# A change to a kernel

A Trainium2 kernel in raw Bass. Each change is traced through the code before it is run; then its result is given, and at the end why.

## The inputs

From the reference program:

~~~python
D_MODEL = 1024
BATCH = 1
SEQ = 512
DEPTH = 2
DEC_BATCH = 8
DEC_SEQ = 1
PAST_LEN = 256
PAGE_SIZE = 128
N_SUB = 3
POOL_WINDOWS = (2, 4, 8, 16)
POOL_GROUPS = 4
POOL_GROUP_DIM = D_MODEL // 16
POOL_WIDTH = POOL_GROUPS * POOL_GROUP_DIM
POOL_STATE = max(POOL_WINDOWS) - 1
HGRN_HEADS = 4
HGRN_K = 128
HGRN_V = D_MODEL // 16
HGRN_F_WIDTH = HGRN_HEADS * HGRN_K
HGRN_I_WIDTH = HGRN_HEADS * HGRN_V
HGRN_CHUNK = 64
F_FLOOR = 1e-30
N_HEADS = 8
N_KV_HEADS = 2
HEAD_DIM = 64
GROUP = N_HEADS // N_KV_HEADS
ATTN_WIDTH = N_HEADS * HEAD_DIM
KV_WIDTH = N_KV_HEADS * HEAD_DIM
IDX_HEADS = 4
IDX_DIM = 64
TOPK_MAX = 256
Q_BLOCK = 128
ROPE_THETA = 10000.0
ATTN_SCALE = HEAD_DIM ** -0.5
IDX_SCALE = (IDX_DIM * IDX_HEADS) ** -0.5
NEG_BIG = -1e30
N_BRANCH = 3
D_FF = 2816
EPS = 1e-6
IN_WIDTH = sum(IN_SPLITS)
kernel_name = 'hybrid_pool_hgrn2_dsa_macaron_step'
~~~

The reference program's inputs, by name, type and shape:

~~~text
x_prompt: float32 [1, 512, 1024]
x_sample: float32 [8, 1, 1024]
c_prompt: float32 [1, 1024]
c_sample: float32 [8, 1024]
cache_k: float32 [2, 20, 128, 2, 64]
cache_v: float32 [2, 20, 128, 2, 64]
cache_ki: float32 [2, 20, 128, 64]
page_table: int32 [8, 2]
state_pool: float32 [2, 8, 15, 256]
state_hgrn: float32 [2, 8, 4, 128, 64]
ada_w: float32 [2, 1024, 9216]
ada_b: float32 [2, 9216]
norm_g: float32 [2, 3, 1024]
ffn_wg: float32 [2, 2, 1024, 2816]
ffn_wu: float32 [2, 2, 1024, 2816]
ffn_wd: float32 [2, 2, 2816, 1024]
w_in: float32 [2, 1024, 5956]
pool_w: float32 [2, 4, 64, 64]
pool_scale: float32 [2, 256]
hgrn_lb: float32 [2, 512]
hgrn_onorm: float32 [2, 64]
q_norm: float32 [2, 64]
k_norm: float32 [2, 64]
w_ba: float32 [2, 256, 1024]
w_bb: float32 [2, 256, 1024]
w_bc: float32 [2, 512, 1024]
w_out: float32 [2, 1024, 1024]
~~~

## The kernel

This version passes the check below. Parts that the changes do not touch are left out, as marked.

~~~python
import numpy as np
import concourse.bass as bass
from concourse import mybir
from contextlib import ExitStack
F32 = mybir.dt.float32
F32R = mybir.dt.float32r
U32 = mybir.dt.uint32
I32 = mybir.dt.int32
ACT = mybir.ActivationFunctionType
ALU = mybir.AluOpType
AX = mybir.AxisListType
P = 128
DEPTH = 2
D_MODEL = 1024
KT = D_MODEL // P
SEQ = 512
NB = 8
COLS = SEQ + NB
HALF = COLS // 2
TT = SEQ // P
# ... lines 21 to 27 left out
HH, HK, HV = 4, 128, 64
HIW = HH * HV
NH, NKV, HD = 8, 2, 64
# ... lines 31 to 44 left out
SPLIT_PIECE = 512
SLOT = 2048
ROT = 15
# ... lines 48 to 75 left out
STREAM = [("up00", 12, 1), ("down00", 8, 1), ("up01", 10, 1), ("down01", 8, 1),
          ("mix", 12, 1), ("ga0", 4, 2), ("q0", 2, 1), ("ga1", 4, 2), ("q1", 2, 1), ("gc", 4, 2), ("pc", 2, 2),
# ... lines 78 to 83 left out
    _loads += _n // 2 * _pieces
LAYER_STREAM, LAYER_LOADS = _at, _loads
COLUMNS = {"q0": SLOT // 2, "q1": SLOT // 2}
for _name, _, _ in STREAM:
# ... lines 88 to 93 stand in the diff
for _name in MIX:
    MIX_UNIT[_name] = _at
    _at += {"H": 4, "t": 2}.get(_name[0], 3)
MIX_UNIT["turn"] = _at
# ... lines 98 to 119 left out
def fill_place(i):
    for stage, first, per in (("q0", 0, 2), ("ga1", 4, 4), ("q1", 20, 2), ("gc", 24, 4)):
        if first <= i < first + per * STREAM_SLOTS[stage]:
            return (stage,) + divmod(i - first, per)
# ... lines 124 to 128 left out
        stage, slot, place = fill_place(i)
# ... lines 130 to 149 left out
    if stage[0] in "qp":
# ... lines 151 to 180 left out
    for sub, steps in ADA_GAPS.items():
# ... lines 182 to 192 left out
    pieces, at = [], 0
# ... lines 194 to 227 left out
        for hd in range(HH):
# ... lines 229 to 292 left out
def build(nc, d):
    ctx = ExitStack()
    with ctx:
        cursor = [16512]
        def sb(name, shape, dt=F32, at=None):
            size = 4 * int(np.prod(shape[1:]))
            if at is None:
                at = cursor[0]
                cursor[0] += -(-size // 32) * 32
            assert at + size <= 229368, (name, at + size)
            return nc.alloc_sbuf_tensor_at(name, list(shape), dt, offset=at)
        x_at = cursor[0]
        x = sb("x", [P, KT, COLS])
        h_hi_at = cursor[0]
        h_hi = sb("h_hi", [P, KT, SEQ + P], F32R)
        h_lo_at = cursor[0]
        h_lo = sb("h_lo", [P, KT, SEQ + P], F32R)
        raw = [sb(f"raw{j}", [P, SLOT]) for j in range(2)]
        w_hi = [sb(f"w_hi{j}", [P, SLOT], F32R) for j in range(2)]
        w_lo = [sb(f"w_lo{j}", [P, SLOT], F32R) for j in range(2)]
        ada_row = sb("ada_row", [P, ADA_COLS])
        mod = [sb(f"mod{j}", [P, 24, CC]) for j in range(N_SUB)]
        ada_select = sb("ada_select", [P, ADA_CHUNKS, CC])
        ada_b = sb("ada_b", [P, DEPTH * N_SUB, 24])
        norm_g = sb("norm_g", [P, DEPTH * N_SUB, KT])
        cond = sb("cond", [P, KT, CC])
        ident = sb("ident", [P, P])
        ones = sb("ones", [P, P])
        lb = sb("lb", [P, DEPTH, HH])
        lb_rest = sb("lb_rest", [P, DEPTH, HH])
        lb_tmp = sb("lb_tmp", [P, 4, HH])
        onorm = sb("onorm", [P, DEPTH, HV])
        pool_scale = sb("pool_scale", [P, DEPTH, 2])
        col_select = sb("col_select", [P, 2 * NB - 1])
        spread_idx = sb("spread_idx", [NB, NB, IDXH])
        spread_heads = sb("spread_heads", [NB, NB * NH])
        gather_heads = sb("gather_heads", [NB * NH, NB])
        page_ids = sb("page_ids", [1, NB * PAGES], I32)
# ... lines 331 to 336 stand in the diff
        mid_hi = area("mid_hi", [P, UP[0], COLS], 0, F32R)
        mid_lo = area("mid_lo", [P, UP[0], COLS], 24960, F32R)
        silu_g = area("silu_g", [P, 2, HALF], 49920)
        ada_ring = [area(f"ada_ring{j}", [P, ADA_CHUNKS, ADA_COLS], 58560 + 4096 * j) for j in range(ADA_RING)]
# ... lines 341 to 344 left out
        ada_low = sb("ada_low", [P, KT, SEQ + P], at=h_lo_at)
        ada_high = sb("ada_high", [P, KT, SEQ + P], at=h_hi_at)
        sq = area("sq", [P, COLS], 54400)
        sq_sum = area("sq_sum", [P, COLS], 56480)
# ... lines 349 to 355 stand in the diff
        gamma = area("gamma", [P, 2, HD], 6720)
        rope = area("rope", [P, TT + 1, 2, HD], 12480)
        rot_ms = area("rot_ms", [P, 4, TT + 1, ROT], 15040)
        hq = [area(f"hq{j}", [P, COLS], 16640 + 2080 * j) for j in range(2)]
# ... lines 360 to 367 left out
        vals = area("vals", [P, TT + 1, NKV * HD], 33280)
# ... lines 369 to 372 left out
        pool_u = area("pool_u", [P, TT + 1, 256], 44512)
# ... lines 374 to 379 left out
        rot = area("rot", [P, TT + 1, ROT, HD], 44512)
# ... lines 381 to 384 left out
        h_i = area("h_i", [P, TT + 1, HIW], 63712)
        h_g = area("h_g", [P, TT + 1, HIW], 68832)
# ... lines 387 to 445 left out
        bank = [ctx.enter_context(nc.psum_tensor(f"bank{b}", [P, 512], F32)) for b in range(8)]
# ... lines 447 to 453 left out
        w_loaded = [sem(f"w_loaded{j}") for j in range(2)]
# ... lines 455 to 462 left out
        main_full = sem("main_full")
# ... lines 464 to 529 left out
        def main_unit(l, stage, n=0):
# ... lines 531 to 536 left out
        def wait_main(eng, unit):
            eng.wait_ge(main_full, unit + 1)
# ... lines 539 to 545 left out
        def main_use(l, stage, r=0):
            return (LAYER_MAIN * l + MAIN0[stage]) // 4 + r
        def slot_use(l, stage, r=0):
            return (LAYER_STREAM * l + STREAM0[stage]) // 2 + r
        def slot_loads(l, stage, r=0):
            return 16 * (LAYER_LOADS * l + LOADS0[stage] + PIECES[stage] * (r + 1))
        def mix_unit(l, name, n=0):
            return main_unit(l, "mix", MIX_UNIT[name] + n)
        def partial_unit(l, n, hf):
            return main_unit(l, "q1" if n >= 4 else "q0", 4 * (n % 4) + 2 * hf)
        def wait_unit_taken(eng, unit):
            eng.wait_ge(main_taken[unit % 4], unit // 4 + 1 + PRIMED)
        class Chain:
# ... lines 559 to 564 left out
            def note(self, ins):
                ins.then_inc(self.sem, 1)
                self.n += 1
            def after(self, open_):
                self.eng.wait_ge(self.sem, self.n + self.extra - open_)
# ... lines 570 to 605 left out
        def rotate(chain_, step, xs, tmp, table):
# ... lines 607 to 614 left out
            elif step == 2:
                chain_.link(v.tensor_tensor(xs, xs, over_rows(0, slice(0, HD)), ALU.mult))
            elif step == 3:
# ... lines 618 to 620 left out
        def _(sp):
            sp.dma_start(cond[:], d["cond"]).then_inc(cond_loaded, 16)
            def load_ada(n):
                kind, i = ada_buffer(n)
                sub, part, k = n // KT // ADA_PARTS, n // KT % ADA_PARTS, n % KT
                if ada_previous(n) is not None:
                    sp.wait_ge(ada_used, ada_previous(n) + 1)
                for half_, first, at, count in ada_pieces(n):
# ... lines 629 to 634 left out
                    sp.dma_start(dst, d["ada"][sub * ADA_SLOTS + half_ * KT + k, :, first:first + count])\
                      .then_inc(ada_loaded[ada_semaphore(n)], 16)
            for k in range(2):
                sp.dma_start(x[:, 4 * k:4 * k + 4, :], d["x"][:, 4 * k:4 * k + 4, :]).then_inc(x_loaded, 16)
            for n in range(10):
                load_ada(n)
            def load_w(l, stage, r, j):
                use = slot_use(l, stage, r)
                sp.wait_ge(w_split[j], use + PRIMED)
                n = COLUMNS[stage]
                sp.dma_start(raw[j][:, 0:n],
                             d["w"][bass.ds(l * LAYER_SLOTS + SLOT0[stage] + 2 * r + j, 1), :, 0:n]
                             .rearrange("o p n -> p (o n)")).then_inc(w_loaded[j], 16)
# ... lines 648 to 657 stand in the diff
                                 d["w"][l * LAYER_SLOTS + GATE_SOURCE[source], :, at * KT * P:(at + 1) * KT * P])                      .then_inc(w_loaded[j], 16)
            def load_yab(l, stage, slot):
                j, first = slot % 2, 2 * (stage == "q1")
                sp.wait_ge(w_split[j], slot_use(l, stage, slot // 2) + PRIMED)
                sp.dma_start(raw[j][:, 0:KT * P].rearrange("p (t n) -> p t n", t=2),
                             d["w"][l * LAYER_SLOTS + BRANCH_SOURCE[first + slot]]
                             .rearrange("p (t n) -> p t n", t=2)[:, :, 0:KT * P // 2]).then_inc(w_loaded[j], 16)
            def load_yc(l, slot):
                j = slot % 2
                sp.wait_ge(w_split[j], slot_use(l, "pc", slot // 2) + PRIMED)
                for i in range(2):
                    sp.dma_start(raw[j][:, i * KT * P:(i + 1) * KT * P].rearrange("p (t n) -> p t n", t=2),
                                 d["w"][l * LAYER_SLOTS + BRANCH_SOURCE[2 * slot + i]]
                                 .rearrange("p (t n) -> p t n", t=2)[:, :, KT * P // 2:]).then_inc(w_loaded[j], 16)
# ... lines 672 to 675 left out
            sp.wait_ge(const_loaded, 16 * 12)
            pages = [sp.value_load(page_ids[0:1, n:n + 1], min_val=0, max_val=d["cache_k"].shape[1] - 1)
                     for n in range(NB * PAGES)]
            def load_pages(l, dst, src, loaded):
                for n, page in enumerate(pages):
                    sp.dma_start(dst[:, n // PAGES, n % PAGES, :],
                                 src[l, bass.ds(page, 1)].rearrange("o p n -> p (o n)")).then_inc(loaded, 16)
            def load_ffn(l, stage, first=0):
                if not any(key[:2] == (l, stage) for key in ADA_LOAD):
                    with sp.Fori(first // 2, STREAM_SLOTS[stage] // 2) as r:
# ... lines 686 to 688 left out
                for slot in range(STREAM_SLOTS[stage]):
                    if slot >= first:
                        load_w(l, stage, slot // 2, slot % 2)
                    if (l, stage, slot) == (0, "up10", 3):
                        wait_main(sp, main_unit(l, "out", 15))
                    if slot == 2 and any(n in ADA_SPREAD for n in ADA_LOAD.get((l, stage, slot), ())):
                        wait_main(sp, main_unit(l, stage.replace("down", "up"), 4 * UP[1] - 1))
                    for n in ADA_LOAD.get((l, stage, slot), ()):
                        load_ada(n)
            for l in range(DEPTH):
# ... lines 699 to 713 left out
                for slot in range(4):
                    load_gates(l, "gc", slot, ((2, 2 * slot), (2, 2 * slot + 1)))
                    if slot == 0:
                        sp.wait_ge(logits_full, STEPS * l + 4)
                        load_pages(l, ki_page, d["cache_ki"], ki_loaded)
                sp.wait_ge(rotT_copied, l + 1)
                sp.wait_ge(logits_full, STEPS * (l + 1))
# ... lines 721 to 725 left out
                sp.wait_ge(mrg_lo_ready, 2 * KT * (l + 1))
# ... lines 727 to 730 left out
            sp.wait_ge(x_updated, x_updates(DEPTH * N_SUB))
            for k in range(2):
                sp.dma_start(d["y"][:, 4 * k:4 * k + 4, :], x[:, 4 * k:4 * k + 4, :]).then_inc(stored, 16)
            sp.wait_ge(pool_stored, 48 * DEPTH)
            sp.wait_ge(kv_stored, 48 * DEPTH)
            sp.wait_ge(hgrn_p_stored, 16 * DEPTH)
            sp.wait_ge(hgrn_s_stored, 16 * DEPTH)
            sp.wait_ge(stored, 32)
        @block.gpsimd
        def _(pool):
# ... lines 741 to 744 left out
            pool.memset(h_hi[:, :, COLS:].bitcast(F32), 0.0).then_inc(setup_done, 1)
            pool.memset(h_lo[:, :, COLS:].bitcast(F32), 0.0).then_inc(setup_done, 1)
            def split(l, stage, r, j):
                n = COLUMNS[stage]
                pool.wait_ge(head_split[j], slot_use(l, stage, r) + 1)
                for first in range(0, n, SPLIT_PIECE):
                    cols = slice(first, min(n, first + SPLIT_PIECE))
# ... lines 752 to 793 left out
        def _(act):
            steps = Chain(act, scalar_step)
# ... lines 796 to 808 left out
            s.activation(cond[:], cond[:], ACT.Silu).then_inc(cond_ready, 1)
            act.wait_ge(lb_exp, 1)
            s.activation(lb_tmp[:, 0:2, :], lb_tmp[:, 0:2, :], ACT.Exp).then_inc(lb_exp, 1)
            def head(l, stage, r, j, filled):
                act.wait_ge(w_loaded[j], slot_loads(l, stage, r))
                if filled is not None:
                    act.wait_ge(main_full, filled)
                n = COLUMNS[stage]
                s.copy(w_hi[j][:, 0:n], raw[j][:, 0:n]).then_inc(head_split[j], 1)
# ... lines 818 to 864 left out
            def norm(sub):
# ... lines 866 to 877 left out
                for k in range(KT):
                    act.wait_ge(scaled_ready, 9 * sub + (k + 2 if k else 1))
                    if sub == 0:
                        s.copy(h_hi[:, k, 0:SEQ], scaled[:, k, :]).then_inc(h_hi_ready, 1)
                    else:
                        s.activation(h_hi[:, k, 0:SEQ], scaled[:, k, :], ACT.Identity,
                                     bias=md[:, k, 0:1]).then_inc(h_hi_ready, 1)
                    if k == 0:
                        act.wait_ge(scaled_ready, 9 * sub + 2)
                        s.copy(h_hi[:, :, SEQ:COLS], h_s[:]).then_inc(h_hi_ready, 1)
                    if sub == 0 and 1 <= k <= 4:
                        act.wait_ge(w_loaded[1], slot_loads(0, "up00"))
                        cols = slice((k - 1) * SPLIT_PIECE, k * SPLIT_PIECE)
                        last = s.copy(w_hi[1][:, cols], raw[1][:, cols])
# ... lines 892 to 900 left out
            def mixer_loads(l):
# ... lines 902 to 905 left out
                load_sp(gamma[:], d["gamma"][l, 0:ROT:NH].partition_broadcast(P)).then_inc(rope_loaded, 16)
                load_sp(rope[:], d["rope"]).then_inc(rope_loaded, 16)
                load_sp(levels[:], d["levels"][:, 0:MASKED]).then_inc(levels_loaded, 16)
            squares_of = {"aq0": 1, "aq1": 2, "kv": 3}
            heads_of = {"kv": slice(8, 10), "aq0": slice(0, 8, 2), "aq1": slice(1, 8, 2), "iq": slice(10, 14)}
# ... lines 911 to 920 stand in the diff
                    s.copy(h_i[:, tl, :], src).then_inc(done, 1)
                elif name == "hg":
                    s.activation(h_g[:, tl, :], src, ACT.Silu).then_inc(done, 1)
                elif name == "kv":
                    s.copy(rot[:, tl, 8:10, :].rearrange("p t h n -> p t (h n)"), src[:, :, 0:P])
                    s.copy(vals[:, tl, :], src[:, :, P:2 * P]).then_inc(done, 1)
                else:
                    s.copy(rot[:, tl, heads_of[name], :], src.rearrange("p t (h n) -> p t h n", n=HD)).then_inc(done, 1)
                if u == 2:
                    head_after(l, "mix", MIX.index(name))
                if u == 2 and name in squares_of:
                    rows = 2 if name == "kv" else 4
                    act.wait_ge(rot_reduced, 4 * l + squares_of[name] - 1)
                    wait_unit_taken(act, unit)
                    s.activation(rot_sq[:, :, 0:rows, :], rot[:, :, heads_of[name], :], ACT.Square).then_inc(rot_squared, 1)
            def thin_units(l):
                s.copy(thin[:, COLS:], h_hi[0:HD + IDXH, 0, COLS:].bitcast(F32))
                for hf in range(2):
                    unit = mix_unit(l, "thin", hf)
                    wait_main(act, unit)
                    s.copy(thin[:, half(hf)], bank[unit % 4][0:HD + IDXH, 0:HALF]).then_inc(main_taken[unit % 4], 1)
                head_after(l, "mix", MIX.index("thin"))
            def thin_turned(l):
                unit = mix_unit(l, "turn")
                wait_main(act, unit)
                src = bank[unit % 4][:, 0:(TT + 1) * (HD + IDXH)].rearrange("p (t n) -> p t n", t=TT + 1)
                s.copy(rot[:, :, 14, :], src[:, :, 0:HD])
                s.copy(wi[:], src[:, :, HD:HD + IDXH]).then_inc(main_taken[unit % 4], 1)
                wait_unit_taken(act, unit)
# ... lines 950 to 956 stand in the diff
                              d["state_pool"][l].rearrange("(b j) c -> b j c", j=POOL_STATE)[:, 1:, :])\
                   .then_inc(pool_stored, 16)
            def pool_sums(l):
                for c in range(2):
                    src, done = wait_side(act, l, "pooled", c)
                    s.copy(pooled[:, c, 0:SEQ], src[:, :]).then_inc(done, 1)
                src, done = wait_side(act, l, "pooled", 2)
                s.copy(pooled[:, :, SEQ:COLS], src[:, 0:2 * NB].rearrange("p (c n) -> p c n", c=2)).then_inc(done, 1)
# ... lines 965 to 970 left out
            def projection(l, hd, b):
                which, hf = divmod(b, 2)
                unit = mix_unit(l, f"H{hd}", b)
                wait_main(act, unit)
                if which == 0:
                    s.copy(hq[hd % 2][:, half(hf)], bank[unit % 4][:, 0:HALF]).then_inc(main_taken[unit % 4], 1)
# ... lines 977 to 980 left out
                if hf == 1:
                    head_after(l, "mix", MIX.index(f"H{hd}"))
            def wide_level(l, hd, h):
# ... lines 984 to 986 left out
                for s0 in range(0, P, 2 * h):
                    last = s.copy(att[s0:s0 + h, :, s0 + h:s0 + 2 * h], sv[s0:s0 + h, :, s0 + h:s0 + 2 * h])
                last.then_inc(done, 1)
            def outputs(l, hd):
                src, done = wait_side(act, l, "o", hd)
                s.copy(h_o[:, 0:TT, hd, :], src[:, 0:TT * HV].rearrange("p (c n) -> p c n", c=TT)).then_inc(done, 1)
            def turned_keys(l, hd):
                src, done = wait_side(act, l, "kbT", hd)
                s.copy(kbT[:], src[:, :].rearrange("p (c n) -> p c n", c=TT)).then_inc(done, 1)
            def hgrn(l):
# ... lines 997 to 999 left out
                for u in range(3):
                    token_unit(l, "hi", u)
                for b in range(4):
                    projection(l, 0, b)
                pool_sums(l)
# ... lines 1005 to 1010 stand in the diff
                    for u in range(3):
                        token_unit(l, name, u)
                    if hd + 1 < HH:
# ... lines 1014 to 1019 left out
                    else:
# ... lines 1021 to 1023 left out
                        token_unit(l, "hg", 0)
                        wide_level(l, hd, 64)
                    turned_keys(l, hd)
                token_unit(l, "hg", 1)
                token_unit(l, "hg", 2)
# ... lines 1029 to 1032 left out
            def gate_group(l, stage, slot, group):
                unit = main_unit(l, stage, 4 * slot + group)
                a, hf = divmod(group, 2)
# ... lines 1036 to 1047 left out
            def first_gates(l):
# ... lines 1049 to 1057 left out
                s.copy(h_o[0:NB, TT, :, :].rearrange("p h v -> p (h v)"), src[0:NB, 0:HIW]).then_inc(done, 1)
# ... lines 1059 to 1063 left out
                act.dma_start(d["k_out"][l], rot[:, :, 8:10, :].rearrange("p t h n -> p t (h n)")).then_inc(kv_stored, 16)
                act.dma_start(d["ki_out"][l], rot[:, :, 14, :]).then_inc(kv_stored, 16)
                act.dma_start(d["v_out"][l], vals[:]).then_inc(kv_stored, 16)
# ... lines 1067 to 1080 left out
                for c in range(3):
                    src, _ = wait_side(act, l, "ybT", c)
                    if c < 2:
                        s.copy(yab_hi[:, 2 + c, 0:SEQ], src[:, :]).then_inc(y_hi_ready, 1)
# ... lines 1085 to 1126 left out
            def values(l, k):
                unit = main_unit(l, "values", k)
                wait_main(act, unit)
                tiles, cols = values_cols(k)
                s.copy(yc_hi[:, tiles, cols], bank[unit % 4][:, 0:2 * P].rearrange("p (c n) -> p c n", c=2))\
                 .then_inc(y_hi_ready, 1)
            def turned_probs(l, step):
# ... lines 1134 to 1142 left out
                for i, src in enumerate(turn_outs(step)):
                    act.wait_ge(turn_full, TURNS[STEPS] * l + TURNS[step] + i + 1)
                    s.copy(dst[:, i, 0:nb, :], src.rearrange("p (b n) -> p b n", b=nb)).then_inc(turn_taken, 1)
# ... lines 1146 to 1169 left out
            def sample_attention(l):
# ... lines 1171 to 1181 left out
                s.copy(wi_sel[:], src[0:NB * IDXH, 0:NB]).then_inc(done, 1)
                sample_fill(l, 1)
                sample_fill(l, 2)
                for j in range(4):
                    src, done = wait_side(act, l, "kT_page", j)
                    s.copy(kT_s[:, 2 * j:2 * j + 2, 0:PAST], src[:, :].rearrange("p (b n) -> p b n", b=2)).then_inc(done, 1)
# ... lines 1188 to 1194 left out
            def merge(l):
                for i in range(2 * KT):
                    n, hf = divmod(i, 2)
                    wait_unit_taken(act, main_unit(l, "pc", i))
                    s.copy(mrg_hi[:, n, half(hf)], part[:, i % 2, :]).then_inc(mrg_hi_ready, 1)
# ... lines 1200 to 1223 left out
        def _(dve):
            v = nc.vector
            steps = Chain(dve, vector_step)
# ... lines 1227 to 1272 left out
            def norm(sub):
# ... lines 1274 to 1307 left out
                v.tensor_tensor(h_s[:], h_s[:], md[:, 0:8, 1:CC], ALU.add).then_inc(scaled_ready, 1)
# ... lines 1309 to 1363 left out
            def residual(l, stage, sub, per_slot, slots):
# ... lines 1365 to 1367 left out
                def tile(r, n):
                    at = r * tiles + n
                    for hf in range(2):
                        b = (2 * n + hf) % 4
                        wait_main(dve, main_unit(l, stage, 2 * tiles * r + 2 * n + hf))
                        if hf == 0:
                            cols = slice(0, HALF)
                        else:
                            cols = slice(HALF, SEQ)
# ... lines 1377 to 1414 left out
            def rotary_step(l, name, step):
                if step == 0:
                    for u in range(3):
                        wait_unit_taken(dve, mix_unit(l, name, u))
# ... lines 1419 to 1422 left out
            def last_rows(l):
                for u in range(3):
                    wait_unit_taken(dve, mix_unit(l, "kv", u))
                wait_unit_taken(dve, mix_unit(l, "turn"))
# ... lines 1427 to 1456 left out
            def hgrn(l):
# ... lines 1458 to 1462 left out
                def start(hd):
                    wait_unit_taken(dve, mix_unit(l, f"H{hd}", 1))
                    wait_unit_taken(dve, mix_unit(l, f"H{hd}", 2))
                    wait_unit_taken(dve, mix_unit(l, f"H{hd}", 3))
# ... lines 1467 to 1537 left out
            def sample_state(l):
# ... lines 1539 to 1571 left out
                v.tensor_tensor(h_o[:].rearrange("p t h v -> p t (h v)"), h_o[:].rearrange("p t h v -> p t (h v)"),
                                h_g[:], ALU.mult).then_inc(yb_ready, 1)
# ... lines 1574 to 1637 left out
            def values_tail(l, k):
                unit = main_unit(l, "values", k)
                tiles, cols = values_cols(k)
                dve.wait_ge(y_hi_ready, Y_HEADS * l + 7 + k + 1)
                v.tensor_tensor(yc_lo[:, tiles, cols], bank[unit % 4][:, 0:2 * P].rearrange("p (c n) -> p c n", c=2),
                                yc_hi[:, tiles, cols].bitcast(F32), ALU.subtract).then_inc(main_taken[unit % 4], 1)
# ... lines 1644 to 1664 left out
            def fill(l, i):
# ... lines 1666 to 1669 left out
                for hf in range(2):
                    for branch in range(2):
                        unit = main_unit(l, stage, 8 * slot + 4 * place + 2 * hf + branch)
                        wait_main(dve, unit)
                        if hf == branch == 0:
                            for group in range(4):
                                wait_unit_taken(dve, main_unit(l, "ga1" if n >= 4 else "ga0", 4 * (n % 4) + group))
# ... lines 1677 to 1801 left out
        def _(pe):
# ... lines 1803 to 1851 left out
            def statistics(sub):
# ... lines 1853 to 1863 left out
                for out, cols in parts:
                    mm(out, ones[:], sq_last[:, cols], start=False, stop=True).then_inc(side_full, 1)
# ... lines 1866 to 1869 left out
            def split_products(outs, ks, w, xs):
                for out, k, (wh, wl), (xh, xl) in zip(outs, ks, w, xs):
# ... lines 1872 to 1874 left out
                    if k == KT - 1:
                        last.then_inc(main_full, 1)
# ... lines 1877 to 1905 left out
            def up_slot(l, stage, r, j):
                wait_slot(l, stage, r, j)
                use = main_use(l, stage, 2 * r + j)
                for hf in range(2):
                    for which in range(2):
                        take_main(2 * hf + which, use)
                        product(bank[2 * hf + which][:, 0:HALF], [(which * KT + k, k) for k in range(KT)],
                                (lambda n: weights(j)[0](n), lambda n: weights(j)[1](n)),
                                moving(h_hi, h_lo, hf)).then_inc(main_full, 1)
            def down(l, stage, tiles):
# ... lines 1916 to 1918 left out
                def first_slot():
                    wait_slot(l, stage, 0, 0)
                    for hf in range(2):
# ... lines 1922 to 1930 left out
                        last.then_inc(main_full, 1)
                def slot(r, j):
                    wait_slot(l, stage, r, j)
                    for hf in range(2):
                        take_main(2 * j + hf, main_use(l, stage, r))
                        product(bank[2 * j + hf][:, 0:HALF], [(k, k) for k in range(tiles)], weights(j),
                                moving(mid_hi, mid_lo, hf)).then_inc(main_full, 1)
# ... lines 1938 to 1947 left out
                        ada_after(l, stage, n)
            def take_unit(unit):
                pe.wait_ge(main_taken[unit % 4], unit // 4 + PRIMED)
            def wait_mix(l, name):
# ... lines 1952 to 1962 stand in the diff
                return mm(out, h_hi[:, k, cols], w_lo[j][:, wcols], start=False, stop=(k == KT - 1))
            def token_group(l, name, g):
                u, i = divmod(g, 2)
# ... lines 1966 to 1991 stand in the diff
                unit = mix_unit(l, "thin", hf)
                take_unit(unit)
                product(bank[unit % 4][0:HD + IDXH, 0:HALF], [(k, k) for k in range(KT)],
                        (thin_cols(w_hi[j]), thin_cols(w_lo[j])), moving(h_hi, h_lo, hf)).then_inc(main_full, 1)
            def thin_turn(l):
                unit = mix_unit(l, "turn")
                take_unit(unit)
                for n in range(2):
                    wait_unit_taken(pe, mix_unit(l, "thin", n))
# ... lines 2001 to 2003 left out
                last.then_inc(main_full, 1)
            def pool_branch(l):
                pe.wait_ge(pool_loaded, 80 * (l + 1))
                for u in range(3):
                    wait_unit_taken(pe, mix_unit(l, "u", u))
                for c in range(2):
                    out = open_side(l, "pooled", c)
                    for g in (2 * c, 2 * c + 1):
                        rows = slice((g % 2) * 64, (g % 2) * 64 + 64)
                        ch = slice(g * POOL_G, (g + 1) * POOL_G)
                        for t in range(TT):
                            o = out[rows, t * P:(t + 1) * P]
                            last = mm(o, pool_u[:, t, ch], windows[:, 1 if t == 0 else 0, g, :], start=True, stop=(t == 0))
                            if t > 0:
                                last = mm(o, pool_u[:, t - 1, ch], windows[:, 2, g, :], start=False, stop=True)
                    last.then_inc(side_full, 1)
                out = open_side(l, "pooled", 2)
                for g in range(4):
                    rows = slice((g % 2) * 64, (g % 2) * 64 + 64)
                    ch = slice(g * POOL_G, (g + 1) * POOL_G)
# ... lines 2024 to 2035 left out
            def turn_rotated(l, t):
# ... lines 2037 to 2039 left out
                for part_ in range(2):
# ... lines 2041 to 2045 left out
                    if part_ == 1:
                        for a in range(2):
                            last = mm(out[a * HD:(a + 1) * HD, 3 * n:4 * n], rt[:, ROT - 1, :], ident[0:n, 0:n],
                                      start=True, stop=True)
                    last.then_inc(side_full, 1)
            def hgrn_projection(l, hd, b):
                which, hf = divmod(b, 2)
                j = wait_mix(l, f"H{hd}")
                unit = mix_unit(l, f"H{hd}", b)
                take_unit(unit)
                product(bank[unit % 4][:, 0:HALF], [(which * KT + k, k) for k in range(KT)], weights(j),
                        moving(h_hi, h_lo, hf)).then_inc(main_full, 1)
            def hgrn(l):
                pairs = PAIRS * l
                def outputs(hd):
                    vs = slice(hd * HV, (hd + 1) * HV)
# ... lines 2062 to 2065 left out
                    for c in range(TT):
                        o = out[:, c * HV:(c + 1) * HV]
                        last = mm(o, att[:, c, :], h_i[:, c, vs], start=True, stop=(c == 0))
                        if c > 0:
                            last = mm(o, qm[hd % 2][:, c * P:(c + 1) * P], chain[:, c - 1, :], start=False, stop=True)
                    last.then_inc(side_full, 1)
                wait_unit_taken(pe, mix_unit(l, "hi", 0))
                wait_unit_taken(pe, mix_unit(l, "hi", 1))
# ... lines 2074 to 2086 stand in the diff
                        pe.wait_ge(pair_ready, pairs)
                        for c in range(TT):
                            cs = slice(c * P, (c + 1) * P)
                            qt = hq[hd % 2] if n == 0 else qm[hd % 2]
# ... lines 2091 to 2094 left out
                    if hd + 1 < HH:
                        hgrn_projection(l, hd + 1, 3)
                    else:
                        token_group(l, "hg", 1)
                    pairs += 1
                    pe.wait_ge(pair_ready, pairs)
                    out = open_side(l, "kbT", hd)
                    for c in range(TT):
                        cs = slice(c * P, (c + 1) * P)
# ... lines 2104 to 2110 stand in the diff
                    out = open_side(l, "delta", hd)
                    wait_side_taken(pe, l, "kbT", hd)
                    for c in range(TT):
# ... lines 2114 to 2120 stand in the diff
                wait_slot(l, stage, slot // 2, slot % 2)
                unit = main_unit(l, stage, 4 * slot + group)
                take_unit(unit)
                a, hf = divmod(group, 2)
                product(bank[unit % 4][:, 0:HALF], [(a * KT + k, k) for k in range(KT)], weights(slot % 2),
                        moving(h_hi, h_lo, hf)).then_inc(main_full, 1)
            def yab_tile(l, stage, slot, place):
                wait_slot(l, stage, slot // 2, slot % 2)
                for hf in range(2):
                    for branch in range(2):
                        unit = main_unit(l, stage, 8 * slot + 4 * place + 2 * hf + branch)
                        take_unit(unit)
                        product(bank[unit % 4][:, 0:HALF],
                                [(4 * place + 2 * branch + k, 2 * branch + k) for k in range(2)],
                                weights(slot % 2), moving(yab_hi, yab_lo, hf)).then_inc(main_full, 1)
# ... lines 2136 to 2141 left out
            def broadcast_inputs(l, j):
                out = open_side(l, "i_bcast", j)
                for i in range(2):
                    last = mm(out[:, i * HIW:(i + 1) * HIW], row_select[:, 2 * j + i, :], h_i[0:NB, TT, :],
                              start=True, stop=True)
                last.then_inc(side_full, 1)
            def first_gates(l):
# ... lines 2149 to 2151 left out
                for group in range(2):
                    gate_group(l, "ga0", 0, group)
# ... lines 2154 to 2236 left out
            def values(l, k):
# ... lines 2238 to 2247 left out
                last.then_inc(main_full, 1)
# ... lines 2249 to 2263 left out
            def sample_attention(l):
# ... lines 2265 to 2325 left out
                mm(out[0:NB * NH, 0:P], own_prob[:], vals[0:NB, TT, :], start=False, stop=True).then_inc(side_full, 1)
# ... lines 2327 to 2329 left out
            def merge(l):
                sample_fill(l, 8)
                wait_side_taken(pe, l, "s_oT")
                for slot in range(2):
                    wait_slot(l, "pc", 0, slot)
                    for i in range(8):
                        unit = main_unit(l, "pc", 8 * slot + i)
                        take_unit(unit)
                        product(bank[unit % 4][:, 0:HALF], [(4 * (i // 2) + k, k) for k in range(4)],
                                weights(slot), moving(yc_hi, yc_lo, i % 2)).then_inc(main_full, 1)
# ... lines 2340 to 2372 left out
            for l in range(DEPTH):
                for f in range(2):
# ... lines 2375 to 2377 left out
                    for p_ in range(2):
                        ffn_up(l, f"up{f}{p_}", UP[p_], sub if p_ == 0 else None)
                        down(l, f"down{f}{p_}", UP[p_])
                    if f == 0:
# ... lines 2382 to 2393 stand in the diff
                        hgrn(l)
                        first_gates(l)
                        prompt_attention(l)
                        sample_attention(l)
                        merge(l)
def kernel(**inputs):
# ... lines 2400 to 2408 left out
    w = np.zeros((DEPTH * LAYER_SLOTS, P, SLOT), np.float32)
    for l in range(DEPTH):
        at = LAYER_SLOTS * l
        w_in = a["w_in"][l]
        cuts = np.cumsum((256, 512, 512, 256, 256, 512, 128, 128, 256, 64, 4))
        u, hq, hf, hi, hg, aq, ak, av, iq, ik, iw, gl = np.split(w_in, cuts, axis=1)
# ... lines 2415 to 2425 left out
        token = [u, hi, hg, aq[:, 0:256], aq[:, 256:512], np.concatenate([ak, av], 1), iq,
# ... lines 2427 to 2437 left out
        for stage, slots in order.items():
# ... lines 2439 to 2509 left out
~~~

## The check

Each version is built for the chip and then run in the instruction-level simulator with its race detector on. The run must end, and the outputs must be finite and agree with the reference within bounds. A version can fail by a data race, a semaphore race, a deadlock, NaN or inf, wrong values, a read of memory that it has not written, or a refusal by the build. The simulator fills memory that was never written with NaN and refuses most reads of bytes that still belong to an earlier tile.

## Change 1, to the kernel above

~~~diff
--- before.py
+++ after.py
@@ -88,6 +88,7 @@
     COLUMNS.setdefault(_name, USED.get(_name, SLOT))
 MIX = ("u", "hi", "H0", "aq0", "H1", "iq", "H2", "aq1", "H3", "kv", "thin", "hg")
 BESIDE = ("aq0", "iq", "aq1", "kv")
+TOKENS = ("u", "hi", "aq0", "iq", "aq1", "kv", "hg")
 MIX_SOURCE = {n: SLOT0["token"] + i for i, n in enumerate(("u", "hi", "hg", "aq0", "aq1", "kv", "iq", "thin"))}
 MIX_SOURCE.update({f"H{hd}": SLOT0["hgrn"] + hd for hd in range(HH)})
 MIX_UNIT, _at = {}, 0
@@ -331,6 +332,7 @@
         x_tmp = sb("x_tmp", [P, NB])
         sqrt_warm = sb("sqrt_warm", [P, 1])
         eps = sb("eps", [P, 1])
+        h_s = sb("h_s", [P, KT, NB])
         base = cursor[0]
         def area(name, shape, at, dt=F32):
             return sb(name, shape, dt, base + at)
@@ -349,7 +351,6 @@
         scaled = area("scaled", [P, KT, SEQ], 16640)
         sq_last = area("sq_last", [P, COLS], 33024)
         root = area("root", [P, COLS], 39264)
-        h_s = area("h_s", [P, KT, NB], 41344)
         yab_hi = area("yab_hi", [P, 4, COLS], 0, F32R)
         yab_lo = area("yab_lo", [P, 4, COLS], 8320, F32R)
         rope_q = area("rope_q", [P, TT + 1, 2, HD], 4160)
@@ -648,10 +649,14 @@
             def load_mix(l, slot):
                 j = slot % 2
                 sp.wait_ge(w_split[j], slot_use(l, "mix", slot // 2) + PRIMED)
+                if slot >= 2 and MIX[slot - 2] in TOKENS:
+                    wait_main(sp, mix_unit(l, MIX[slot - 2], 0))
                 sp.dma_start(raw[j][:], d["w"][l * LAYER_SLOTS + MIX_SOURCE[MIX[slot]]]).then_inc(w_loaded[j], 16)
             def load_gates(l, stage, slot, tiles):
                 j = slot % 2
                 sp.wait_ge(w_split[j], slot_use(l, stage, slot // 2) + PRIMED)
+                if (stage, slot) == ("ga0", 1):
+                    wait_main(sp, mix_unit(l, "hg", 0))
                 for i, (branch, n) in enumerate(tiles):
                     source, at = divmod(3 * n + branch, 2)
                     sp.dma_start(raw[j][:, i * KT * P:(i + 1) * KT * P],
@@ -911,10 +916,25 @@
             def token_unit(l, name, u):
                 unit = mix_unit(l, name, u)
                 wait_main(act, unit)
-                tl = slice(2 * u, 2 * u + 2) if u < 2 else slice(TT, TT + 1)
-                nt = 2 if u < 2 else 1
-                src = bank[unit % 4][:, 0:256 * nt].rearrange("p (t n) -> p t n", t=nt)
                 done = main_taken[unit % 4]
+                if u == 0:
+                    for a in range(4):
+                        src = bank[unit % 4][32 * a:32 * a + NB, 0:HD]
+                        cols = slice(a * HD, (a + 1) * HD)
+                        if name == "u":
+                            last = s.copy(pool_u[0:NB, TT, cols], src)
+                        elif name == "hi":
+                            last = s.copy(h_i[0:NB, TT, cols], src)
+                        elif name == "hg":
+                            last = s.activation(h_g[0:NB, TT, cols], src, ACT.Silu)
+                        elif name == "kv" and a >= 2:
+                            last = s.copy(vals[0:NB, TT, (a - 2) * HD:(a - 1) * HD], src)
+                        else:
+                            last = s.copy(rot[0:NB, TT, (list(range(ROT))[heads_of[name]])[a], :], src)
+                    last.then_inc(done, 1)
+                    return
+                tl = slice(2 * u - 2, 2 * u)
+                src = bank[unit % 4][:, 0:512].rearrange("p (t n) -> p t n", t=2)
                 if name == "u":
                     s.copy(pool_u[:, tl, :], src).then_inc(done, 1)
                 elif name == "hi":
@@ -950,7 +970,7 @@
                 s.activation(ki_sq[:], rot[:, :, 14, :], ACT.Square).then_inc(rot_squared, 1)
             def pool_stores(l):
                 wait_unit_taken(act, mix_unit(l, "u", 2))
-                wait_unit_taken(act, mix_unit(l, "u", 1))
+                wait_unit_taken(act, mix_unit(l, "u", 0))
                 act.dma_start(d["pool_p"][l], pool_u[P - POOL_STATE:P, TT - 1, :]).then_inc(pool_stored, 16)
                 act.dma_start(d["pool_s"][l, :, POOL_STATE - 1, :], pool_u[0:NB, TT, :]).then_inc(pool_stored, 16)
                 act.dma_start(d["pool_s"][l, :, 0:POOL_STATE - 1, :],
@@ -1005,6 +1025,11 @@
                 pool_products(l)
                 act.wait_ge(x_stored, 32 * (l + 1))
                 act.wait_ge(pool_stored, 48 * (l + 1))
+                zeros = h_hi[:, :, COLS:].bitcast(F32)
+                steps.note(s.copy(rot[:, TT].rearrange("p r n -> p (r n)").rearrange("p (k n) -> p k n", k=KT), zeros))
+                steps.note(s.copy(vals[:, TT].rearrange("p (k n) -> p k n", k=2), zeros[:, 0:2, 0:HD]))
+                steps.note(s.copy(h_g[:, TT].rearrange("p (k n) -> p k n", k=4), zeros[:, 0:4, 0:HD]))
+                steps.after(0)
                 for hd, name in enumerate(BESIDE):
                     if hd > 0:
                         outputs(l, hd - 1)
@@ -1952,11 +1977,11 @@
                 slot = MIX.index(name)
                 wait_slot(l, "mix", slot // 2, slot % 2)
                 return slot % 2
-            def token_tile(l, name, u, i, k):
+            def token_tile(l, name, g, k):
                 j = MIX.index(name) % 2
-                t = 2 * u + i
-                out = bank[mix_unit(l, name, u) % 4][:, 256 * i:256 * (i + 1)]
-                cols = slice(t * P, (t + 1) * P)
+                u, i = divmod(g, 2)
+                out = bank[mix_unit(l, name, u + 1) % 4][:, 256 * i:256 * (i + 1)]
+                cols = slice(g * P, (g + 1) * P)
                 wcols = slice(k * 256, (k + 1) * 256)
                 mm(out, h_hi[:, k, cols], w_hi[j][:, wcols], start=(k == 0), stop=False)
                 mm(out, h_lo[:, k, cols], w_hi[j][:, wcols], start=False, stop=False)
@@ -1966,26 +1991,42 @@
                 if g == 0:
                     wait_mix(l, name)
                 if i == 0:
-                    take_unit(mix_unit(l, name, u))
+                    take_unit(mix_unit(l, name, u + 1))
                 for k in range(KT):
-                    last = token_tile(l, name, u, i, k)
-                if i == 1 or u == 2:
+                    last = token_tile(l, name, g, k)
+                if i == 1:
                     last.then_inc(main_full, 1)
+            def sample_rows(l, name, k):
+                slot = MIX.index(name)
+                unit = mix_unit(l, name, 0)
+                if k == 0:
+                    pe.wait_ge(w_loaded[slot % 2], slot_loads(l, "mix", slot // 2))
+                    take_unit(unit)
+                for a in range(4):
+                    at = k * 256 + a * HD
+                    last = mm(bank[unit % 4][32 * a:32 * a + NB, 0:HD], h_s[:, k, :], raw[slot % 2][:, at:at + HD],
+                              start=(k == 0), stop=(k == KT - 1))
+                if k == KT - 1:
+                    last.then_inc(main_full, 1)
+            def sample_group(l, name):
+                for k in range(KT):
+                    sample_rows(l, name, k)
             def first_token(l):
                 wait_mix(l, "u")
-                for u in range(3):
+                for u in (1, 2):
                     take_unit(mix_unit(l, "u", u))
                 for k in range(KT):
                     wait_h(N_SUB * l + 1, k)
-                    for u in range(3 if k < KT - 1 else 2):
-                        token_tile(l, "u", u, 0, k)
-                for u in range(3):
-                    if u == 2:
-                        last = token_tile(l, "u", 2, 0, KT - 1)
-                    else:
-                        for k in range(KT):
-                            last = token_tile(l, "u", u, 1, k)
+                    sample_rows(l, "u", k)
+                    for g in (0, 2):
+                        last = token_tile(l, "u", g, k)
+                    if k < KT - 1:
+                        sample_rows(l, "hi", k)
+                for g in (1, 3):
+                    for k in range(KT):
+                        last = token_tile(l, "u", g, k)
                     last.then_inc(main_full, 1)
+                sample_rows(l, "hi", KT - 1)
             def thin_products(l, hf):
                 j = wait_mix(l, "thin")
                 thin_cols = lambda w: (lambda k: w[:, k * 256:k * 256 + HD + IDXH])
@@ -2074,13 +2115,18 @@
                 wait_unit_taken(pe, mix_unit(l, "hi", 2))
                 for hd in range(HH):
                     for n, h in enumerate(LEVELS):
-                        if 1 <= n < 5 and hd + n > 1:
-                            token_group(l, BESIDE[hd], n)
-                        elif n >= 5 and hd + 1 < HH:
+                        if hd == 0 and n in (2, 3):
+                            token_group(l, BESIDE[0], n)
+                        elif hd == 0 and n in (4, 5, 6):
+                            hgrn_projection(l, 1, n - 4)
+                        elif hd > 0 and 1 <= n < 5:
+                            token_group(l, BESIDE[hd], n - 1)
+                        elif 0 < hd < HH - 1 and n >= 5:
                             hgrn_projection(l, hd + 1, n - 5)
-                        elif n in (5, 6):
+                        elif hd == HH - 1 and n in (5, 6):
                             thin_products(l, n - 5)
-                        elif n == 7:
+                        elif hd == HH - 1 and n == 7:
+                            sample_group(l, "hg")
                             token_group(l, "hg", 0)
                         out = open_side(l, "level", hd, h)
                         pairs += 1
@@ -2104,7 +2150,7 @@
                         last = nc.tensor.transpose(out[:, cs], hk[hd % 2][:, cs], ident[:])
                     last.then_inc(side_full, 1)
                     if hd + 1 < HH:
-                        token_group(l, BESIDE[hd + 1], 0)
+                        sample_group(l, BESIDE[hd + 1])
                     else:
                         token_group(l, "hg", 2)
                     vs = slice(hd * HV, (hd + 1) * HV)
@@ -2114,7 +2160,6 @@
                         last = mm(out[:, c * HV:(c + 1) * HV], kbT[:, c, :], h_i[:, c, vs], start=True, stop=True)
                     last.then_inc(side_full, 1)
                 token_group(l, "hg", 3)
-                token_group(l, "hg", 4)
                 outputs(HH - 1)
                 thin_turn(l)
             def gate_group(l, stage, slot, group):
@@ -2382,12 +2427,13 @@
                         statistics(sub + 1)
                         first_token(l)
                         ada_turn(ADA_PARTS * (sub + 2))
-                        for g in range(5):
+                        for g in range(4):
                             token_group(l, "hi", g)
                         ada_turn(ADA_PARTS * (sub + 2) + 1)
                         for b in range(4):
                             hgrn_projection(l, 0, b)
                         pool_branch(l)
+                        sample_group(l, BESIDE[0])
                         token_group(l, BESIDE[0], 0)
                         pool_products(l)
                         token_group(l, BESIDE[0], 1)
~~~

### Trace

1. The diff in order.
- `TOKENS` is added.
- `h_s` moves from the overlay area (41344) to its own `sb` tile of 8\*8\*4 = 256 bytes, which shifts `base` by 256.
- `load_mix` and `load_gates` get `wait_main` before overwriting `raw[j]`.
- `token_unit`: unit 0 becomes four 8-row blocks at PSUM partitions 0/32/64/96; units 1 and 2 hold tiles 0-1 and 2-3.
- `pool_stores` waits for unit 0 instead of unit 1.
- ACT zeroes `rot`, `vals` and `h_g` at row `TT`.
- PE: `token_tile` is renumbered, `sample_rows` is new, and `first_token`, the level loop and the group counts change.

2. Does PE still raise `main_full` in unit order? With u at relative unit 0, `MIX` gives u 0-2, hi 3-5, H0 6-9, aq0 10-12, H1 13-16, iq 17-19, H2 20-23, aq1 24-26, H3 27-30, kv 31-33, thin 34-35, hg 36-38, turn 39. In `first_token`, `sample_rows(l,"u",7)` raises unit 0. Group 1 raises 1, group 3 raises 2, and hi at k=7 raises 3. The hi groups 0-3 raise 4 and 5; H0 raises 6-9. `sample_group(aq0)` raises 10, groups 0-1 raise 11.

3. Levels, hd=0: n=2,3 run aq0 groups 2,3 (unit 12), n=4,5,6 run H1 products 0-2 (13-15), n=7 matches no arm, and product 3 follows (16). Then iq rows raise 17. hd=1: n=1..4 raise 18 and 19, n=5..7 raise 20-22, then 23 and aq1 rows 24. hd=2 runs alike to 31. hd=3: n=1..4 raise 32, 33; n=5,6 raise thin 34, 35; n=7 raises hg rows 36 and starts 37. Group 1 raises 37, group 3 raises 38, turn 39. All 40 come in order, and the dropped group 4 is accounted for.

4. Can `take_unit` block for ever? `first_token` holds four units in four different banks, whose earlier users belong to the finished stage. At hd=3, n=7, `token_group(hg,0)` takes 37, which needs 33 released. ACT runs `token_unit(kv, 0..2)` at the head of that iteration, and its unit-2 copy increments before the `rot_reduced` wait. Unit 36 needs 32, released earlier still. At hd=0, 14 and 15 need 10 and 11, evacuated in ACT's first loop lines. The ACT lines between are left out, but PE only produces the moved units earlier.

5. `raw` is now read by PE; can SP overwrite it? Slot s reuses the buffer of s-2. Slot 2 waits for unit 0, 3 for 3, 5 for 10, 7 for 17, 9 for 24, 11 for 31. `raw[1]` after hg is rewritten by ga0 slot 1, which waits for 36. H and thin are not read raw. Each wait is on an increment attached to the last sample matmul, and four products per k precede it; matmuls complete in program order, as the Trainium skill's TensorE page states. Every overwrite is covered.

6. Do those waits make a cycle? Unit 0 of slot s-2 needs only loads up to s-1. Unit 10, wanted by slot 5, needs H0 (slot 2), aq0 (slot 3) and `pool_branch`, not slot 5. ACT's head for slot s follows unit 2 of slot s-2, after its unit 0. The printed order closes; SP lines 699-713 are left out.

7. Who writes `h_s` before PE? DVE's final add increments `scaled_ready`; ACT waits `9 * sub + 2`, copies it to `h_hi[:, :, SEQ:COLS]` and increments `h_hi_ready`. The former `first_token` read those columns of tile 4 right after `wait_h(…, 0)`, so that wait already covers the copy, hence the add. The tile must survive to `sample_group(hg)`; outside the overlay it does. The next norm is behind the mixer's outputs.

8. Are the operands legal and the accumulation right? Both are F32, K=128, M=8, N=64, with `raw` columns k\*256+a\*64, matching `wcols`. Four groups are open in one bank, each with its own start. The Trainium skill's PSUM page makes the cleared zone bank × 32-partition quadrant, and groups in different quadrants independent; 0/32/64/96 are distinct. No clearing crosses over.

9. ACT's unit-0 mapping: `list(range(15))[heads_of]` gives aq0 0,2,4,6, aq1 1,3,5,7, iq 10-13 and kv 8,9, with kv a=2,3 going to `vals` columns 0 and 64. Only the last copy increments, but the engine is in-order. `head_after` and the squares stay at u==2, after both other units. `pool_p` needs tile 3 (unit 2) and `pool_s` row `TT` (unit 0): both are waited on.

10. Does anything now read unwritten rows 8..127 at `TT`? The zero source is [128, 8, 120]: 960 = 15\*64 fills `rot[:,TT]`, 2\*64 fills `vals`, 4\*64 fills `h_g`. Pool memset it at setup, and the tile-4 products depended on it. `steps.note` and `steps.after(0)` order zeros before later writes. So `rot_sq`, the k/v stores and the `h_o`\*`h_g` product read defined values. `h_i` and `pool_u` are not zeroed: printed `TT` reads use `h_i[0:NB, TT` and `pool_u[0:NB, TT`. Lines 2024-2035 of the pooling are left out.

11. Zeros are written earlier than the tiles used to be; do overlays collide? `rot[:,TT]` is 59872-63712, `vals[:,TT]` 35328-35840, `h_g[:,TT]` 72928-73952. `sq_last` ends at 35104. `pool_u` ends at 49632, and the copies follow `pool_products`, `x_stored` and `pool_stored`. A ring slice could reach 72928, yet the printed load gate waits for "out" unit 15. Other overlays in left-out lines cannot be checked.

12. Forecast: no fault follows from the printed lines. The riskiest new access is PE reading `raw[j]` while SP refills it, closed by `wait_main(sp, mix_unit(l, MIX[slot - 2], 0))` and the ga0 wait. Remaining doubt sits in an unseen full-partition read of `pool_u` or an unseen overlay under the early zeros. The version should pass.

Verdict before the run: it passes the check (chance of passing: 77 in 100).

### Result

The version passed the check. It also gave the right result on a Trainium2 chip.

## Why change 1 passed

A near version read memory that it had not written, or went out of bounds:

~~~text
RuntimeError: Attempt to read data for sbuf tensor rot_150 (id: 107) accessed memory that's potentially conflicting with
  - ada_ring0_85 (line 304, 
~~~

From that version to this one:

~~~diff
--- before.py
+++ after.py
@@ -1026,4 +1026,9 @@
                 act.wait_ge(x_stored, 32 * (l + 1))
                 act.wait_ge(pool_stored, 48 * (l + 1))
+                zeros = h_hi[:, :, COLS:].bitcast(F32)
+                steps.note(s.copy(rot[:, TT].rearrange("p r n -> p (r n)").rearrange("p (k n) -> p k n", k=KT), zeros))
+                steps.note(s.copy(vals[:, TT].rearrange("p (k n) -> p k n", k=2), zeros[:, 0:2, 0:HD]))
+                steps.note(s.copy(h_g[:, TT].rearrange("p (k n) -> p k n", k=4), zeros[:, 0:4, 0:HD]))
+                steps.after(0)
                 for hd, name in enumerate(BESIDE):
                     if hd > 0:
~~~

The place most easily broken is row `TT` of the token buffers. Before the change a token tile of 128 columns, with columns `COLS:` of `h_hi` and `h_lo` set to zero by `pool.memset`, gave all 128 partitions of that row a value. Now `token_unit` at `u == 0` copies only partitions `0:NB`, so partitions 8 to 127 get nothing from the matmul. Readers still take the whole row: `rot_sq[:, :, 0:rows, :]` is squared from `rot[:, :, heads_of[name], :]`, `k_out` and `v_out` store all 128 partitions of their heads at `TT`, and `h_o[:]` is multiplied by all of `h_g[:]`.

The `zeros` copies fill `rot[:, TT]`, `vals[:, TT]` and `h_g[:, TT]`, and `steps.after(0)` waits for them before the eight-row copies.

The near version lacks just these five lines, and its message names `rot` against `ada_ring0`. The offsets agree: `rot[:, TT]` is 59872 to 63712 and `ada_ring0` starts at 58560. The first such read is likely the `aq0` square; the message does not name the instruction. The deciding rule is the stated check, confirmed by the message: most reads of bytes of an earlier tile are refused until they are written under the new name. Faults in `vals` and `h_g` without their copies were not run separately.

The trace in hindsight. Step 10 decided it: it asked what fills partitions 8 to 127 at `TT`, counted the 960 values of the zero source, and tied them to the whole-row readers. Recounting the unit order 0 to 39, the load waits on units 0, 3, 10, 17, 24, 31 and 36, and the three row ranges agrees with the code. The overlay question of step 11 rested partly on left-out lines, as did the unprinted pooling reads in step 10 and the SP order in step 6. The passing run settles that these caused no failure in the check, and the correct chip run is separate evidence. Step 12 named the refill of `raw[j]` as riskiest; by the printed lines that wait is needed too, but its removal was not run.

To carry over. When a matmul that filled all partitions of a tile is narrowed to a few rows, list every reader that still takes all partitions and find the write that defines the remaining ones in that overlay before the first such read.
